# A change to a kernel

A Trainium2 kernel in raw Bass. Each change is traced through the code before it is run; then its result is given, and at the end why.

## The inputs

From the reference program:

~~~python
D_MODEL = 1024
BATCH = 1
SEQ = 256
DEPTH = 2
GRID_W = 64
CTX_LEN = 256
N_MIXERS = 4
DIFF_MIXER = 0
NA_MIXER = 1
GQA_MIXER = 2
CONV_MIXER = 3
HEAD_DIM = 64
ATTN_SCALE = HEAD_DIM ** -0.5
DIFF_HEADS = D_MODEL // (2 * HEAD_DIM)
NA_HEADS = D_MODEL // HEAD_DIM
NA_WR = 8
NA_WC = 16
NA_QC = 16
NA_KC = NA_QC + NA_WC
GQA_Q_HEADS = D_MODEL // HEAD_DIM
GQA_KV_HEADS = 4
GQA_GROUP = GQA_Q_HEADS // GQA_KV_HEADS
ROPE_THETA = 10000.0
Q_BLOCK = 128
CONV_WIDTH = 3
N_EXPERTS = 16
N_GROUPS = 4
GROUP_SIZE = N_EXPERTS // N_GROUPS
GROUP_SCORE_TOPK = 2
TOPK_GROUPS = 1
TOP_K = 2
EXPERT_FF = 512
NORM_EPS = 1e-6
NEG_INF = -1e30
kernel_name = 'hybrid_interleaved_diffusion_trunk_shared_router_moe'
_drawn_inputs = setup_inputs
def setup_inputs(seed: int = 0) -> dict:
    key = jax.random.key(seed)
    keys = iter(jax.random.split(key, 64))
    def nrm(shape, scale):
        return jax.random.normal(next(keys), shape, jnp.float32) * scale
    def gain(shape):
        return 1.0 + nrm(shape, 0.02)
    n_a, n_b, n_c, n_d = (len(range(m, DEPTH, N_MIXERS)) for m in range(N_MIXERS))
    d = D_MODEL
    fan = d ** -0.5
    return {
        'x': nrm((BATCH, SEQ, d), 1.0),
        'c': nrm((BATCH, d), 1.0),
        'ctx': nrm((BATCH, CTX_LEN, d), 1.0),
        'c_ctx': nrm((d,), 1.0),
        'ada_w': nrm((DEPTH, d, 6 * d), 0.5 * fan),
        'ada_b': nrm((DEPTH, 6 * d), 0.02),
        'norm1_g': gain((DEPTH, d)),
        'norm2_g': gain((DEPTH, d)),
        'final_norm_g': gain((d,)),
        'diff_w_qkv': nrm((n_a, d, 3 * d), fan),
        'diff_w_o': nrm((n_a, d, d), fan),
        'diff_lambda_q1': nrm((n_a, HEAD_DIM), 0.1),
        'diff_lambda_k1': nrm((n_a, HEAD_DIM), 0.1),
        'diff_lambda_q2': nrm((n_a, HEAD_DIM), 0.1),
        'diff_lambda_k2': nrm((n_a, HEAD_DIM), 0.1),
        'diff_subln_g': gain((n_a, 2 * HEAD_DIM)),
        'na_w_qkv': nrm((n_b, d, 3 * d), fan),
        'na_w_o': nrm((n_b, d, d), fan),
        'na_rpb': nrm((n_b, NA_HEADS, 2 * NA_WR - 1, 2 * NA_WC - 1), 0.1),
        'gqa_w_qkv': nrm((n_c, d, (GQA_Q_HEADS + 2 * GQA_KV_HEADS) * HEAD_DIM), fan),
        'gqa_w_o': nrm((n_c, GQA_Q_HEADS * HEAD_DIM, d), fan),
        'gqa_q_norm_g': gain((n_c, HEAD_DIM)),
        'gqa_k_norm_g': gain((n_c, HEAD_DIM)),
        'conv_w_in': nrm((n_d, d, 3 * d), fan),
        'conv_w': nrm((n_d, CONV_WIDTH, d), CONV_WIDTH ** -0.5),
        'conv_w_out': nrm((n_d, d, d), fan),
        'router_w': nrm((d, N_EXPERTS), fan),
        'router_bias': nrm((N_EXPERTS,), 0.01),
        'moe_w_gate': nrm((DEPTH, N_EXPERTS, d, EXPERT_FF), fan),
        'moe_w_up': nrm((DEPTH, N_EXPERTS, d, EXPERT_FF), fan),
        'moe_w_down': nrm((DEPTH, N_EXPERTS, EXPERT_FF, d), EXPERT_FF ** -0.5),
    }
def setup_inputs(seed=0):
    import zlib
    import numpy as np
    out = dict(_drawn_inputs(seed))
    spreads = {}
    factors = {'final_norm_g': 9.164, 'diff_subln_g': 3.757, 'na_rpb': 25.848}
    for name, (base, spread) in spreads.items():
        noise = np.random.default_rng([zlib.crc32(name.encode()), seed]).standard_normal(out[name].shape)
        drawn = base * np.exp(spread * noise) if base else spread * noise
        out[name] = jnp.asarray(drawn.astype(out[name].dtype))
    for name, factor in factors.items():
        out[name] = (out[name] * factor).astype(out[name].dtype)
    return out
~~~

## The kernel

This version passes the check below. Parts that the changes do not touch are left out, as marked.

~~~python
import math
from contextlib import ExitStack
import numpy as np
import concourse.bass as bass
from concourse import mybir
F32 = mybir.dt.float32
F32R = mybir.dt.float32r
I32 = mybir.dt.int32
ALU = mybir.AluOpType
ACT = mybir.ActivationFunctionType
X_AXIS = mybir.AxisListType.X
P = 128
D = 1024
KC = D // P
SEQ = 256
CTX = 256
LAYERS = 2
TILES = (SEQ + CTX) // P
CTX_TILES = CTX // P
GRID_W = 64
GRID_H = SEQ // GRID_W
HD = 64
# ... lines 23 to 26 left out
NA_WR, NA_WC = 8, 16
RPB_H, RPB_W = 2 * NA_WR - 1, 2 * NA_WC - 1
ROPE_THETA = 10000.0
LAMBDA_INIT = 0.8 - 0.6 * math.exp(-0.3 * 0)
N_EXP, N_GRP = 16, 4
GRP = N_EXP // N_GRP
FF = 512
# ... lines 34 to 46 stand in the diff
for _name, _n in CONST_PARTS:
    CONST_AT[_name] = (_at, _at + _n)
    _at += _n
CONST_COLS = _at
VEC_ROWS = {"c_ctx": (0, 8), "c": (8, 16), "norm1": (16, 32), "norm2": (32, 48), "subln": (48, 49)}
N_VEC = 49
def constants():
    t = np.zeros((P, CONST_COLS), np.float32)
    def put(name, a):
        lo, hi = CONST_AT[name]
        t[:, lo:hi] = a
    p = np.arange(P)
    put("ident", np.eye(P))
    mirrored = p // GRID_W * GRID_W + GRID_W - 1 - p % GRID_W
    put("mirror", mirrored[:, None] == p[None, :])
# ... lines 62 to 68 stand in the diff
    put("token", p[:, None] + P * np.arange(TILES) + 1)
    put("dest", p[:, None] + P * np.arange(2 * TILES) + 1)
    tok = np.arange(SEQ)
    inv = (np.float32(ROPE_THETA) ** (-np.arange(HD // 4, dtype=np.float32) / np.float32(HD // 4))).astype(np.float32)
# ... lines 73 to 83 left out
def build_trunk(nc, x, c, ctx, c_ctx, ada_w, ada_b, norm1_g, norm2_g, final_norm_g, diff_w_qkv, diff_w_o,
# ... lines 85 to 87 left out
    with ExitStack() as stack:
        def sb(name, shape, dt=F32):
            return stack.enter_context(nc.sbuf_tensor(name, shape, dt))
        def sem(name):
            return stack.enter_context(nc.semaphore(name))
        with ExitStack() as shared:
            def part(name, shape):
                return shared.enter_context(nc.sbuf_tensor(name, shape, F32R))
# ... lines 96 to 106 left out
        with nc.sbuf_tensor("expert_sets", [P, 2, 3, KC * STRIP], F32) as expert_sets:
# ... lines 108 to 113 left out
        cst = sb("cst", [P, CONST_COLS])
        resid = sb("resid", [P, TILES, D])
        qT = sb("qT", [P, KC, TILES * P])
        kT = sb("kT", [P, KC, TILES * P])
# ... lines 118 to 125 left out
        lam = sb("lam", [P, 8])
        subln = sb("subln", [P, 1])
        stat = sb("stat", [P, 4, 4 * DIFF_HEADS])
        att = sb("att", [P, 4, 8])
# ... lines 130 to 138 stand in the diff
        lam_in = val[:, 3, 0:4 * HD].rearrange("p (a b) -> p a b", b=HD)
        NORM_AT = {"1 of 0": 0, "sub": TILES, "2 of 0": TILES + 1, "1 of 1": 2 * TILES + 1, "2 of 1": 3 * TILES + 1}
        def norm_step(name):
            return NORM_AT[name] + 1
        def squares(name):
# ... lines 144 to 162 stand in the diff
        mod_dram = [nc.dram_tensor(f"mod_rows_{l}", [96, P], F32) for l in range(LAYERS)]
        def const(name, n=None):
            lo, hi = CONST_AT[name]
            return cst[:, lo:hi]
        ident = const("ident")
# ... lines 168 to 225 left out
        s_ch = [sem(f"choices_{l}") for l in range(LAYERS)]
        s_rk = [sem(f"ranks_{l}") for l in range(LAYERS)]
        s_oh = [sem(f"slot_marks_{l}") for l in range(LAYERS)]
# ... lines 229 to 253 stand in the diff
        QKV = [diff_w_qkv, na_w_qkv]
        WO = [diff_w_o, na_w_o]
        ADA, ADA_QKV, ADA_ATT, ATT_STEP = 12, 4, 16, 3
        qkv_jobs, strips, at = [], [], []
        slot_of_next = 0
        for l in range(LAYERS):
# ... lines 260 to 264 left out
            def add(kind, j, entry, slot=None):
# ... lines 266 to 270 left out
            def add_qkv(g, slot=None):
                last = max(n for n, (gg, _) in enumerate(jobs) if gg == g)
# ... lines 273 to 295 left out
        def before_in_slot(l, slot, j):
            return max((i for i in range(j) if strips[l][i][4] == slot), default=None)
        def expert_slot(l, w):
# ... lines 299 to 304 stand in the diff
        qkv_pos = []
        for l in range(LAYERS):
            gs = list(dict.fromkeys(g for g, _ in qkv_jobs[l]))
            qkv_pos.append([(gs.index(g), sum(gg == g for gg, _ in qkv_jobs[l][:n]), g not in
# ... lines 309 to 311 left out
        def split_wo(eng, l, j):
            st = at[l]["wo", j]
            for half in range(2):
                ks = slice(half * KC // 2, (half + 1) * KC // 2)
                if eng is nc.scalar:
                    wait_strip(eng, l, st)
                    eng.wait_ge(s_sc[l], len(units[l]))
                    eng.copy(wo_high[:, j, ks], strip(l, st)[:, ks]).then_inc(s_whi, 1)
                else:
                    eng.wait_ge(s_whi, HALF_STRIPS * l + 12 + 2 * j + half + 1)
                    eng.tensor_tensor(w_low[:, strips[l][st][4], ks], strip(l, st)[:, ks], wo_high[:, j, ks],
                                      ALU.subtract).then_inc(s_wlo, 1)
        def split_out(eng, l, m):
            t = TILES_OF[l][m]
            for half in range(2):
                ks, cols = slice(half * KC // 2, (half + 1) * KC // 2), slice(t * P, (t + 1) * P)
                if eng is nc.scalar:
                    eng.wait_ge(s_oc[l], 2 * m + half + 1)
# ... lines 330 to 367 left out
        STREAM_BANKS = [(0, 1, 2, 3), (2, 3, 6, 7)]
# ... lines 369 to 406 left out
        NT = [len(t) for t in TILES_OF]
# ... lines 408 to 410 left out
        block = stack.enter_context(nc.Block())
        @block.sync
        def _(sp):
# ... lines 414 to 422 left out
            def load_strip(l, j):
                src, g, _, _, slot = strips[l][j]
                last = before_in_slot(l, slot, j)
                if last is not None:
                    _, _, used, value, _ = strips[l][last]
                    sp.wait_ge(used, value)
                sp.dma_start(strip(l, j), src.rearrange("(k p) n -> p k n", p=P)[:, :, g * STRIP:(g + 1) * STRIP]) \
                    .then_inc(s_ld[l][slot], 16)
# ... lines 431 to 435 left out
            for i, v in enumerate((diff_lambda_q1, diff_lambda_k1, diff_lambda_q2, diff_lambda_k2)):
                sp.dma_start(lam_in[:, i, :], v.broadcast_to([P, HD])).then_inc(s_late, 16)
            sp.dma_start(rbias[:], router_bias.partition_broadcast(P)).then_inc(s_late, 16)
            sp.dma_start(rw[:], router_w.rearrange("(k p) e -> p k e", p=P)).then_inc(s_late, 16)
            def load_rows(l, targets):
                for dst, piece, s in targets:
                    src = bass.AP(mod_dram[l], (piece * KC * 2 + s) * P, [[0, P], [2 * P, KC], [1, P]])
                    sp.dma_start(dst.rearrange("p (k n) -> p k n", n=P), src).then_inc(s_rows, 16)
# ... lines 444 to 452 left out
                load_strip(0, j)
            def store_h(l, tiles):
                for n in tiles:
# ... lines 456 to 462 stand in the diff
                for w in ws:
                    _, _, used, value, _ = strips[l][before_in_slot(l, expert_slot(l, w), len(strips[l]))]
                    sp.wait_ge(used, value)
                    expert_weights(l, w, 0, 1)
            def load_experts(l):
                free = {0: [(s_we, 2 * NT[l])], 2: [(s_hst, 16 * NT[l]), (s_h2t, 2 * NT[l])], 1: [(s_lg, NT[l])]}
                for slot, waits in free.items():
                    w = [expert_slot(l, w) for w in range(3)].index(slot)
                    for used, value in waits:
                        sp.wait_ge(used[l], value)
                    sp.wait_ge(m_wl[l][w], 16)
                    expert_weights(l, w, 1, 0)
                for w in range(3):
                    sp.wait_ge(m_wl[l][w], 16)
                sp.wait_ge(m_wl[l][0], 32)
                sp.wait_ge(s_idx[l], 1)
# ... lines 479 to 496 stand in the diff
                    for k in range(2):
                        src = y_dram[l][k * TILES * P + m * P:k * TILES * P + (m + 1) * P, :]
                        sp.dma_start(val[:, 2 * (m % 2) + k], src).then_inc(s_yl[l][m % 2], 16)
# ... lines 500 to 503 left out
            first_expert(0, (0,))
            store_h(0, range(NT[0] - 1))
            first_expert(0, (1, 2))
# ... lines 507 to 514 stand in the diff
            for par in range(2):
                for h in range(NA_HEADS):
                    src = bass.AP(na_rpb.tensor, h * RPB_H * RPB_W + (NA_WR - 1 - 2 - par) * RPB_W + NA_WC - GRID_W,
                                  [[1, GRID_W], [RPB_W, 6], [1, GRID_W]])
                    sp.dma_start(bias[par * GRID_W:(par + 1) * GRID_W, h], src).then_inc(s_bias, 16)
# ... lines 520 to 528 left out
            _, n1 = load_experts(1)
# ... lines 530 to 533 left out
            sp.wait_ge(s_out, 16 * NT[1])
        @block.gpsimd
        def _(pool):
            def in_turn():
                pool.sem_inc(s_turn, 1)
            fills = [0]
            def fill(dst, value):
                fills[0] += 1
                pool.memset(dst, value).then_inc(s_set, 1)
                pool.wait_ge(s_set, fills[0])
            fill(cond[:], 0.0)
            fill(qT[HD:P], 0.0)
            fill(q_odd0[0:HD], 0.0)
            for l in range(LAYERS):
                pool.wait_ge(s_wm[l], 2 * NT[l])
# ... lines 549 to 600 stand in the diff
                    pool.wait_ge(s_small, 16 * VECTOR_LOADS)
                    pool.wait_ge(s_bias, 16 * 2 * NA_HEADS)
                    table = bias[:].rearrange("p h r c -> p (h r) c")
                    valid = const("valid").unsqueeze(1).to_broadcast([P, NA_HEADS * 6, GRID_W])
                    invalid = const("invalid").unsqueeze(1).to_broadcast([P, NA_HEADS * 6, GRID_W])
                    pool.tensor_tensor(table, table, valid, ALU.mult).then_inc(s_bias_done, 1)
                    pool.wait_ge(s_bias_done, 1)
                    pool.tensor_tensor(table, table, invalid, ALU.add).then_inc(s_bias_done, 1)
        @block.scalar
        def _(act):
            def square_rows(t, src, dst):
                act.activation(dst, src, ACT.Square, accum_out=stat[:, 0, t:t + 1]).then_inc(s_sq, 1)
            act.wait_ge(s_vec, 1)
            act.wait_ge(s_set, 1)
            for s in range(2):
                act.activation(cond[:, :, s], vec[:, 8 * s:8 * s + 8], ACT.Silu).then_inc(s_cond, 1)
            def copy_mod(a):
# ... lines 618 to 620 left out
                act.copy(mod_part(a), ps[:, mod_banks(a)[0]]).then_inc(s_adc, 1)
# ... lines 622 to 636 left out
            for l in range(LAYERS):
# ... lines 638 to 744 left out
                def turned_out(m):
# ... lines 746 to 748 left out
                    for hf in range(2):
                        act.wait_ge(s_ot[l], 2 * m + hf + 1)
                        dst = hT[:, 4 * hf:4 * hf + 4, t * P:(t + 1) * P]
                        src = ps[:, 4 + hf].rearrange("p (k t) -> p k t", t=P)
                        if l == 0:
                            act.activation(dst, src, ACT.Copy, scale=subln[:, 0:1]).then_inc(s_oc[l], 1)
                        else:
                            act.copy(dst, src).then_inc(s_oc[l], 1)
# ... lines 757 to 779 left out
                norm2(NT[l] - 1)
                turned_h(NT[l] - 1)
# ... lines 782 to 798 stand in the diff
                for m in range(2):
                    weigh_first(l, m)
# ... lines 801 to 810 left out
        def _(dve):
            steps = [0]
            def step(ins):
                steps[0] += 1
                ins.then_inc(s_v, 1)
                dve.wait_ge(s_v, steps[0])
# ... lines 817 to 820 left out
            tt, ts, stt = dve.tensor_tensor, dve.tensor_scalar, dve.scalar_tensor_tensor
# ... lines 822 to 865 left out
            for l in range(LAYERS):
# ... lines 867 to 1033 left out
                hi, lo = r3(3, nt * N_GRP, 2), r3(4, nt * N_GRP, 2)
# ... lines 1035 to 1060 left out
                step(tt(w4, rt[:, 8:10, 0:w], rt[:, 1, 0:w].unsqueeze(1).to_broadcast([P, 2, w]), ALU.mult))
                step(dve.tensor_reduce(wts[:, :, 0:nt], w4.rearrange("p i (a b) -> p i a b", b=N_EXP), X_AXIS, ALU.add))
                step(tt(rt[:, 6, 0:nt], wts[:, 0, 0:nt], wts[:, 1, 0:nt], ALU.add))
# ... lines 1064 to 1084 stand in the diff
                    step(tt(w4, rt[:, 2:4, 0:w], rt[:, 8 + k, 0:w].unsqueeze(1).to_broadcast([P, 2, w]), ALU.mult))
                    step(dve.tensor_reduce(rt[:, 13:15, nt * k:nt * (k + 1)],
                                           w4.rearrange("p i (a b) -> p i a b", b=N_EXP), X_AXIS, ALU.add))
                Q = 2 * nt
                slot = const("slot").unsqueeze(1).to_broadcast([P, Q, SLOTS])
                tt(oh_slot[:, 0:Q], slot, rt[:, 13, 0:Q].unsqueeze(2).to_broadcast([P, Q, SLOTS]), ALU.is_equal).then_inc(s_oh[l], 1)
                blk = const("block").unsqueeze(1).to_broadcast([P, Q, BLK_COLS])
                step(tt(oh_blk[:, 0, 0:Q], blk, rt[:, 14, 0:Q].unsqueeze(2).to_broadcast([P, Q, BLK_COLS]), ALU.is_equal))
# ... lines 1093 to 1122 stand in the diff
                for m in range(2):
                    add_experts(l, m)
                if l == 0:
                    for t in range(CTX_TILES):
                        norm1(1, t)
            dve.wait_ge(s_sq, squares("2 of 1") + 2 * NT[1] - 1)
# ... lines 1129 to 1132 left out
            for m, t in enumerate(TILES_OF[1]):
                stt(tokm[:, t], resid[:, t], stat[:, 3, t:t + 1], rows[:, 4], ALU.mult, ALU.mult).then_inc(s_fin, 1)
        @block.tensor
        def _(pe):
            def turn(dst, src, rows_n=P):
                return pe.transpose(dst, src, ident[0:rows_n, 0:rows_n])
# ... lines 1139 to 1141 left out
            turn(ps[:, 7, 0:N_VEC], vec_rows[0:N_VEC, :], N_VEC).then_inc(s_vec_t, 1)
            turn(ps[:, 7, P:P + 96], adab_rows[0:96, :], 96).then_inc(s_vec_t, 1)
# ... lines 1144 to 1146 left out
            def mod_products(a):
# ... lines 1148 to 1153 left out
                for k in range(KC):
                    q = 32 * (k % 4)
                    mm = pe.matmul(ps[q:q + 32, mod_banks(a)[0], :], cond[:, k, :], strip(0, at[0]["ada", a])[:, k, :],
# ... lines 1157 to 1169 left out
            for l in range(LAYERS):
# ... lines 1171 to 1349 left out
                def logits(m):
                    t = TILES_OF[l][m]
                    pe.wait_ge(s_h[l], m + 1)
                    for hf in range(2):
                        if m >= 1:
                            pe.wait_ge((s_h2A, s_h2D)[hf][l], m)
                        for k in range(4):
                            mm = turn(ps[:, 2 + hf, k * P:(k + 1) * P], tokm[:, t, (4 * hf + k) * P:(4 * hf + k + 1) * P])
# ... lines 1358 to 1363 left out
                    for k in range(KC):
                        mm = pe.matmul(ps[:, 6, m * N_EXP:(m + 1) * N_EXP], hT[:, k, t * P:(t + 1) * P], rw[:, k, :],
                                       start=(k == 0), stop=(k == KC - 1))
                    mm.then_inc(s_lg[l], 1)
# ... lines 1368 to 1376 left out
                pe.wait_ge(s_oc[l], 2 * NT[l])
                pe.wait_ge(s_ch[l], 1)
                nt = NT[l]
# ... lines 1380 to 1382 left out
                for j in range(nt):
                    later = both[:, j * N_EXP:(j + 1) * N_EXP].unsqueeze(1).to_broadcast([P, nt - j, N_EXP])
                    mm = pe.matmul(ps[:, 4, (j + 1) * N_EXP:w + N_EXP].rearrange("p (a b) -> p a b", b=N_EXP), ones, later,
                                   start=False, stop=(j == nt - 1))
                mm.then_inc(s_rk[l], 1)
                pe.wait_ge(s_oh[l], 2)
                for q in range(2 * nt):
                    for g in range(GROUPS):
                        mm = pe.matmul(ps[g * SLOTS:(g + 1) * SLOTS, 4, P:P + 2 * BLK_COLS].rearrange("p (i s) -> p i s", i=2),
# ... lines 1392 to 1441 stand in the diff
def kernel(**inputs):
    import concourse.bacc as bacc
    from concourse.bass_utils import run_bass_kernel_spmd
# ... lines 1445 to 1454 left out
~~~

## The check

Each version is built for the chip and then run in the instruction-level simulator with its race detector on. The run must end, and the outputs must be finite and agree with the reference within bounds. A version can fail by a data race, a semaphore race, a deadlock, NaN or inf, wrong values, a read of memory that it has not written, or a refusal by the build. The simulator fills memory that was never written with NaN and refuses most reads of bytes that still belong to an earlier tile.

## Change 1, to the kernel above

~~~diff
--- before.py
+++ after.py
@@ -34,13 +34,13 @@
 STRIP = 512
 NEG = 1e30
 NO_ROW = 100000
-SLOTS = 64
+SLOTS = 32
 GROUPS = P // SLOTS
 MAX_BLOCKS = N_EXP + (2 * (SEQ + CTX) - N_EXP) // SLOTS
-BLK_COLS = MAX_BLOCKS + 1
-LIMITS = 2 * (SEQ + CTX) // SLOTS // 2
+BLK_COLS = MAX_BLOCKS + 3
+ROUND = 1.5 * 2.0 ** 23
 TILES_OF = [list(range(TILES)), list(range(CTX_TILES, TILES))]
-CONST_PARTS = [("ident", P), ("mirror", P), ("before", P), ("slot", SLOTS), ("half", 1), ("limit", LIMITS), ("block", BLK_COLS), ("rev_expert", N_EXP),
+CONST_PARTS = [("ident", P), ("mirror", P), ("before", P), ("slot", SLOTS), ("half", 1), ("block", BLK_COLS), ("rev_expert", N_EXP),
                ("rev_group", N_GRP), ("token", TILES), ("dest", 2 * TILES), ("cos", 2 * 32), ("sin", 2 * 32),
                ("valid", GRID_W), ("invalid", GRID_W)]
 CONST_AT, _at = {}, 0
@@ -62,7 +62,6 @@
     put("before", p[:, None] < p[None, :])
     put("slot", np.broadcast_to(np.arange(SLOTS), (P, SLOTS)))
     put("half", (p // SLOTS)[:, None] - GROUPS)
-    put("limit", np.broadcast_to(SLOTS * np.arange(LIMITS), (P, LIMITS)))
     put("block", np.broadcast_to(np.arange(BLK_COLS), (P, BLK_COLS)))
     put("rev_expert", np.broadcast_to(N_EXP - np.arange(N_EXP), (P, N_EXP)))
     put("rev_group", np.broadcast_to(N_GRP - np.arange(N_GRP), (P, N_GRP)))
@@ -130,9 +129,9 @@
         zeros = cond[:, 0, 2:2 + N_EXP]
         wts = sb("wts", [P, 2, TILES])
         slot_idx = sb("slot_idx", [P, 2 * BLK_COLS], I32)
-        plan = sb("plan", [1, 1 + N_EXP], I32)
-        gather_idx = sb("gather_idx", [P, 1], I32)
-        scatter_idx = sb("scatter_idx", [P, 1], I32)
+        plan = sb("plan", [1, 2 + N_EXP], I32)
+        gather_idx = sb("gather_idx", [P, 2], I32)
+        scatter_idx = sb("scatter_idx", [P, 2], I32)
         ps = stack.enter_context(nc.psum_tensor("ps", [P, 8, 512], F32))
         vec_rows = val[:, 1, 0:P]
         adab_rows = val[:, 2, 0:P]
@@ -144,19 +143,19 @@
             return NORM_AT[name] + (name == "1 of 0")
         FG = FF // GROUPS
         DG = D // GROUPS
-        blk_in = qT[:, 0, :]
-        blk_inT = qT[:, 1, :].rearrange("p (k t) -> p k t", t=P)
+        blk_in = [qT[:, 0, b * DG:(b + 1) * DG] for b in range(2)]
+        blk_inT = qT[:, 1, 0:DG].rearrange("p (k s) -> p k s", s=SLOTS)
         blk_silu = qT[:, 2, 0:FG]
         blk_act = qT[:, 3, 0:FG]
-        blk_actT = qT[:, 4, 0:FG].rearrange("p (k t) -> p k t", t=P)
-        blk_out = kT[:, 0, :]
+        blk_actT = qT[:, 4, 0:FG].rearrange("p (k s) -> p k s", s=SLOTS)
+        blk_out = [kT[:, 0, b * DG:(b + 1) * DG] for b in range(2)]
         q_odd0 = bias[:].rearrange("p h r c -> p (h r c)")[:, 0:KC * TILES * P].rearrange("p (k t) -> p k t", k=KC)
         last_gate0 = [bias[:].rearrange("p h r c -> p (h r c)")[:, s * D:(s + 1) * D] for s in range(2)]
         oh_slot = kT[:, 2, :].rearrange("p (q s) -> p q s", s=SLOTS)
-        oh_blk = kT[:, 3:5, :].rearrange("p a b -> p (a b)").rearrange("p (i q s) -> p i q s", i=2, s=BLK_COLS)
-        above = kT[:, 4, :]
+        oh_blk = kT[:, 3:5, :].rearrange("p a b -> p (a b)")[:, 0:4 * TILES * BLK_COLS] \
+            .rearrange("p (i q s) -> p i q s", i=2, s=BLK_COLS)
         rt = kT[:, 5:7, :].rearrange("p a b -> p (a b)").rearrange("p (i w) -> p i w", w=TILES * N_EXP)
-        slot_tab = rt[:, 0, 0:2 * BLK_COLS]
+        slot_tab = rt[:, 0:2, :].rearrange("p i w -> p (i w)")[:, 0:2 * BLK_COLS]
         ones = kT[:, 1, 0:P]
         h_dram = [nc.dram_tensor(f"h_rows_{l}", [TILES * P, D], F32).ap() for l in range(LAYERS)]
         y_dram = [nc.dram_tensor(f"expert_rows_{l}", [2 * TILES * P, D], F32).ap() for l in range(LAYERS)]
@@ -229,25 +228,23 @@
         s_tab = [sem(f"slot_table_{l}") for l in range(LAYERS)]
         s_idx = [sem(f"plan_ready_{l}") for l in range(LAYERS)]
         m_wl = [[sem(f"expert_{w}_loaded_{l}") for w in ("gate", "up", "down")] for l in range(LAYERS)]
-        m_gt = [sem(f"block_gates_{l}") for l in range(LAYERS)]
-        m_up = [sem(f"block_ups_{l}") for l in range(LAYERS)]
+        m_gu = [sem(f"block_gates_ups_{l}") for l in range(LAYERS)]
         m_dn = [sem(f"block_downs_{l}") for l in range(LAYERS)]
         m_xt = [sem(f"block_in_turned_{l}") for l in range(LAYERS)]
-        m_xc = [sem(f"block_in_copied_{l}") for l in range(LAYERS)]
         m_si = [sem(f"block_silu_{l}") for l in range(LAYERS)]
         m_ac = [sem(f"block_act_{l}") for l in range(LAYERS)]
         m_at = [sem(f"block_act_turned_{l}") for l in range(LAYERS)]
-        m_ae = [sem(f"block_act_turned_copied_{l}") for l in range(LAYERS)]
         m_y = [sem(f"block_out_{l}") for l in range(LAYERS)]
         m_ix = [sem(f"block_indices_{l}") for l in range(LAYERS)]
-        m_ga = [sem(f"block_gathered_{l}") for l in range(LAYERS)]
-        m_sc = [sem(f"block_scattered_{l}") for l in range(LAYERS)]
+        m_ga = [[sem(f"block_gathered_{l}_{b}") for b in range(2)] for l in range(LAYERS)]
+        m_sc = [[sem(f"block_scattered_{l}_{b}") for b in range(2)] for l in range(LAYERS)]
         s_yl = [[sem(f"expert_rows_loaded_{l}_{b}") for b in range(2)] for l in range(LAYERS)]
         s_cb = [sem(f"combined_{l}") for l in range(LAYERS)]
         s_fg = sem("final_gain_loaded")
         s_fms, s_frt = sem("final_mean_squares"), sem("final_roots")
         s_turn = sem("pool_turns")
         s_turn_sp = sem("sp_turns")
+        s_turn_pe = sem("pe_turns")
         s_fin = sem("final_ready")
         s_out = sem("out_stored")
         s_ld = [[sem(f"strip_loaded_{l}_{s}") for s in range(3)] for l in range(LAYERS)]
@@ -299,6 +296,11 @@
             return (strips[l][-1][4] + 1 + w) % 3
         def expert_strip(l, w, which):
             return expert_sets[:, which, expert_slot(l, w), :].rearrange("p (k n) -> p k n", n=D if w == 2 else STRIP)
+        def gate_and_up(l, which, k, g):
+            lo, hi = sorted((expert_slot(l, 0), expert_slot(l, 1)))
+            return expert_sets[:, which, lo:hi + 1:hi - lo, k * STRIP + g * FG:k * STRIP + (g + 1) * FG]
+        def gate_first(l):
+            return expert_slot(l, 0) < expert_slot(l, 1)
         def wait_strip(eng, l, j):
             slot = strips[l][j][4]
             eng.wait_ge(s_ld[l][slot], 16 * sum(entry[4] == slot for entry in strips[l][:j + 1]))
@@ -456,7 +458,7 @@
                     sp.wait_ge(s_h[l], n + 1)
                     sp.dma_start(h_dram[l][n * P:(n + 1) * P, :], tokm[:, TILES_OF[l][n]]).then_inc(s_hst[l], 16)
             def expert_weights(l, w, e, which):
-                w_dram = (moe_w_gate, moe_w_up, moe_w_down)[w][l].rearrange("e (k p) n -> e p k n", p=P)
+                w_dram = (moe_w_gate, moe_w_up, moe_w_down)[w][l].rearrange("e (p k) n -> e p k n", p=P)
                 sp.dma_start(expert_strip(l, w, which), w_dram[bass.ds(e, 1)].rearrange("a p k n -> p (a k) n")) \
                     .then_inc(m_wl[l][w], 16)
             def first_expert(l, ws):
@@ -479,18 +481,19 @@
                 with sp.Fori(0, (N_EXP - 2) // 2) as i:
                     for which in (1, 0):
                         e = 2 * i + (3 - which)
-                        blocks = sp.value_load(plan[0:1, bass.ds(e - 1, 1)], min_val=0, max_val=MAX_BLOCKS)
-                        for w, used in enumerate((m_gt, m_up, m_dn)):
+                        blocks = sp.value_load(plan[0:1, bass.ds(e - 1, 1)], min_val=1, max_val=MAX_BLOCKS)
+                        for w, used in enumerate((m_gu, m_gu, m_dn)):
                             sp.wait_ge(m_wl[l][(w + 1) % 3], e * 16 + 16 * (w == 2))
                             sp.sem_inc(s_turn_sp, 1)
-                            sp.wait_ge(used[l], blocks + 1)
+                            sp.wait_ge(used[l], blocks + (w == 2))
                             expert_weights(l, w, e, which)
                 for w in range(3):
                     sp.wait_ge(m_wl[l][w], 16 * N_EXP)
-                return (sp.value_load(plan[0:1, N_EXP - 1:N_EXP], min_val=0, max_val=MAX_BLOCKS),
-                        sp.value_load(plan[0:1, N_EXP:], min_val=1, max_val=MAX_BLOCKS))
-            def load_expert_rows(l, n):
-                sp.wait_ge(m_sc[l], n * 16 + 32)
+                return (sp.value_load(plan[0:1, N_EXP - 1:N_EXP], min_val=1, max_val=MAX_BLOCKS),
+                        sp.value_load(plan[0:1, N_EXP + 1:], min_val=N_EXP // 2, max_val=(MAX_BLOCKS + 1) // 2))
+            def load_expert_rows(l, pairs):
+                for b in range(2):
+                    sp.wait_ge(m_sc[l][b], pairs * 16 + 16 + 16 * b)
                 for m, t in enumerate(TILES_OF[l]):
                     if m >= 2:
                         sp.wait_ge(s_cb[l], m - 1)
@@ -507,8 +510,8 @@
             store_h(0, range(NT[0] - 1, NT[0]))
             sp.wait_ge(s_modD, 32)
             ring_blocks, n0 = load_experts(0)
-            for j, used in enumerate((m_gt, m_up, m_dn)):
-                sp.wait_ge(used[0], ring_blocks + 1)
+            for j, used in enumerate((m_gu, m_gu, m_dn)):
+                sp.wait_ge(used[0], ring_blocks + (j == 2))
                 load_strip(1, j)
             load_expert_rows(0, n0)
             sp.wait_ge(s_cb[0], NT[0])
@@ -549,52 +552,69 @@
                 fill(ones, 1.0)
                 h_rows = h_dram[l][0:NT[l] * P].rearrange("n (g f) -> (n g) f", g=GROUPS)
                 made = y_dram[l].rearrange("n (g f) -> (n g) f", g=GROUPS)
-                pool.memset(blk_in, 0.0).then_inc(m_ix[l], 1)
+                pool.memset(qT[:, 0, :], 0.0).then_inc(m_ix[l], 1)
                 pool.wait_ge(m_ix[l], 1)
                 pool.wait_ge(s_idx[l], 1)
-                n = pool.value_load(plan[0:1, N_EXP:], min_val=1, max_val=MAX_BLOCKS)
+                pairs = pool.value_load(plan[0:1, N_EXP + 1:], min_val=N_EXP // 2, max_val=(MAX_BLOCKS + 1) // 2)
                 last_row, last_made = pool.to_reg(GROUPS * NT[l] * P - 1), pool.to_reg(GROUPS * 2 * TILES * P - 1)
-                pool.tensor_copy(gather_idx[:], slot_idx[:, 0:1]).then_inc(m_ix[l], 1)
+                def gather(b):
+                    pool.indirect_dma_start(blk_in[b], None, h_rows,
+                                            bass.IndirectOffsetOnAxis(ap=gather_idx[:, b:b + 1], axis=0),
+                                            bounds_check=last_row, oob_is_err=False).then_inc(m_ga[l][b], 16)
+                def scatter(b):
+                    pool.indirect_dma_start(made, bass.IndirectOffsetOnAxis(ap=scatter_idx[:, b:b + 1], axis=0), blk_out[b],
+                                            None, bounds_check=last_made, oob_is_err=False).then_inc(m_sc[l][b], 16)
+                pool.tensor_copy(gather_idx[:], slot_idx[:, 0:2]).then_inc(m_ix[l], 1)
                 pool.wait_ge(m_ix[l], 2)
                 pool.wait_ge(s_hst[l], 16 * NT[l])
-                pool.indirect_dma_start(blk_in, None, h_rows, bass.IndirectOffsetOnAxis(ap=gather_idx[:], axis=0),
-                                        bounds_check=last_row, oob_is_err=False).then_inc(m_ga[l], 16)
-                pool.memset(blk_out, 0.0).then_inc(m_ix[l], 1)
+                for b in range(2):
+                    gather(b)
+                pool.memset(kT[:, 0, :], 0.0).then_inc(m_ix[l], 1)
                 pool.wait_ge(m_ix[l], 3)
-                pool.tensor_copy(scatter_idx[:], slot_idx[:, BLK_COLS:BLK_COLS + 1]).then_inc(m_ix[l], 1)
-                pool.wait_ge(m_ix[l], 4)
-                pool.indirect_dma_start(made, bass.IndirectOffsetOnAxis(ap=scatter_idx[:], axis=0), blk_out, None,
-                                        bounds_check=last_made, oob_is_err=False).then_inc(m_sc[l], 16)
-                with pool.Fori(0, n) as i:
-                    pool.wait_ge(m_ga[l], i * 16 + 16)
-                    pool.wait_ge(m_xt[l], i + 1)
+                pool.tensor_copy(scatter_idx[:, 1:2], slot_idx[:, 2 * BLK_COLS - 1:2 * BLK_COLS]).then_inc(m_ix[l], 1)
+                pool.tensor_copy(scatter_idx[:, 0:1], slot_idx[:, 2 * BLK_COLS - 1:2 * BLK_COLS]).then_inc(m_ix[l], 1)
+                pool.wait_ge(m_ix[l], 5)
+                for b in (1, 0, 1):
+                    scatter(b)
+                for b in range(2):
+                    pool.wait_ge(m_xt[l], b + 1)
+                    pool.tensor_copy(gather_idx[:, b:b + 1], slot_idx[:, b + 2:b + 3]).then_inc(m_ix[l], 1)
+                    pool.wait_ge(m_ix[l], b + 6)
                     in_turn()
-                    pool.tensor_copy(gather_idx[:], slot_idx[:, bass.ds(i + 1, 1)]).then_inc(m_ix[l], 1)
-                    pool.wait_ge(m_ix[l], i * 2 + 5)
+                    gather(b)
+                with pool.Fori(1, pairs) as j:
+                    for b in range(2):
+                        pool.wait_ge(m_xt[l], 2 * j + b + 1)
+                        in_turn()
+                        pool.tensor_copy(gather_idx[:, b:b + 1], slot_idx[:, bass.ds(2 * j + b + 2, 1)]).then_inc(m_ix[l], 1)
+                        pool.wait_ge(m_ix[l], 4 * j + 2 * b + 4)
+                        in_turn()
+                        gather(b)
+                        pool.wait_ge(m_sc[l][b], j * 16 + 16 * b)
+                        in_turn()
+                        pool.tensor_copy(scatter_idx[:, b:b + 1], slot_idx[:, bass.ds(2 * j + b + BLK_COLS - 2, 1)]) \
+                            .then_inc(m_ix[l], 1)
+                        pool.wait_ge(m_ix[l], 4 * j + 2 * b + 5)
+                        in_turn()
+                        pool.wait_ge(m_y[l], 2 * j + b)
+                        in_turn()
+                        scatter(b)
+                for b in range(2):
+                    pool.wait_ge(m_sc[l][b], pairs * 16 + 16 * b)
                     in_turn()
-                    pool.indirect_dma_start(blk_in, None, h_rows, bass.IndirectOffsetOnAxis(ap=gather_idx[:], axis=0),
-                                            bounds_check=last_row, oob_is_err=False).then_inc(m_ga[l], 16)
-                    pool.wait_ge(m_sc[l], i * 16 + 16)
+                    pool.tensor_copy(scatter_idx[:, b:b + 1], slot_idx[:, bass.ds(2 * pairs + b + BLK_COLS - 2, 1)]) \
+                        .then_inc(m_ix[l], 1)
+                    pool.wait_ge(m_ix[l], 4 * pairs + b + 4)
                     in_turn()
-                    pool.tensor_copy(scatter_idx[:], slot_idx[:, bass.ds(i + BLK_COLS, 1)]).then_inc(m_ix[l], 1)
-                    pool.wait_ge(m_ix[l], i * 2 + 6)
-                    pool.wait_ge(m_y[l], i + 1)
+                    pool.wait_ge(m_y[l], 2 * pairs + b)
                     in_turn()
-                    pool.indirect_dma_start(made, bass.IndirectOffsetOnAxis(ap=scatter_idx[:], axis=0), blk_out, None,
-                                            bounds_check=last_made, oob_is_err=False).then_inc(m_sc[l], 16)
-                pool.wait_ge(m_sc[l], n * 16 + 16)
-                in_turn()
-                pool.tensor_copy(scatter_idx[:], slot_idx[:, bass.ds(n + BLK_COLS, 1)]).then_inc(m_ix[l], 1)
-                pool.wait_ge(m_ix[l], n * 2 + 5)
-                pool.wait_ge(m_y[l], n + 1)
-                in_turn()
-                pool.indirect_dma_start(made, bass.IndirectOffsetOnAxis(ap=scatter_idx[:], axis=0), blk_out, None,
-                                        bounds_check=last_made, oob_is_err=False).then_inc(m_sc[l], 16)
+                    scatter(b)
                 if l == 0:
-                    pool.wait_ge(m_dn[0], n + 1)
-                    pool.wait_ge(m_xt[0], n + 1)
-                    pool.wait_ge(m_xc[0], n + 1)
-                    pool.wait_ge(m_ga[0], n * 16 + 16)
+                    pool.wait_ge(m_dn[0], 2 * pairs + 1)
+                    pool.wait_ge(m_xt[0], 2 * pairs + 1)
+                    pool.wait_ge(m_at[0], 2 * pairs + 1)
+                    for b in range(2):
+                        pool.wait_ge(m_ga[0][b], pairs * 16 + 16)
                     in_turn()
                     fill(qT[0:HD, :, 0:CTX], 0.0)
                     fill(qT[HD:P, :, CTX:], 0.0)
@@ -782,17 +802,22 @@
                 act.wait_ge(s_lg[l], NT[l])
                 act.activation(rt[:, 0, 0:NT[l] * N_EXP], ps[:, 6, 0:NT[l] * N_EXP], ACT.Exp, scale=-1.0).then_inc(s_le[l], 1)
                 act.wait_ge(s_idx[l], 1)
-                n = act.value_load(plan[0:1, N_EXP:], min_val=1, max_val=MAX_BLOCKS)
-                def block_inT():
-                    act.copy(blk_inT, ps[:, 2].rearrange("p (k t) -> p k t", t=P)).then_inc(m_xc[l], 1)
-                act.wait_ge(m_xt[l], 1)
-                block_inT()
-                with act.Fori(0, n) as i:
-                    act.wait_ge(m_gt[l], i + 2)
-                    act.wait_ge(m_ac[l], i + 1)
-                    act.activation(blk_silu, ps[:, 0, 0:FG], ACT.Silu).then_inc(m_si[l], 1)
-                    act.wait_ge(m_xt[l], i + 2)
-                    block_inT()
+                pairs = act.value_load(plan[0:1, N_EXP + 1:], min_val=N_EXP // 2, max_val=(MAX_BLOCKS + 1) // 2)
+                def copy_block_out(b):
+                    act.copy(blk_out[b], ps[:, 5, 0:DG]).then_inc(m_y[l], 1)
+                gate = ps[:, 0, 0:FG] if gate_first(l) else ps[:, 0, FG:2 * FG]
+                with act.Fori(0, pairs) as j:
+                    act.activation(att[:, 0, 3:4], att[:, 0, 0:1], ACT.Silu)
+                    for b in range(2):
+                        act.wait_ge(m_gu[l], 2 * j + b + 1)
+                        act.wait_ge(m_ac[l], 2 * j + b + 1)
+                        act.activation(blk_silu, gate, ACT.Silu).then_inc(m_si[l], 1)
+                        act.wait_ge(m_dn[l], 2 * j + b + 1)
+                        act.wait_ge(m_sc[l][1 - b], 16 * j + 16)
+                        copy_block_out(1 - b)
+                act.wait_ge(m_dn[l], 2 * pairs + 1)
+                act.wait_ge(m_sc[l][1], 16 * pairs + 16)
+                copy_block_out(1)
                 if l == 0:
                     for half in range(2):
                         split_weights(act, 1, 0, half)
@@ -1064,21 +1089,19 @@
                 step(dve.reciprocal(rt[:, 7, 0:nt], rt[:, 6, 0:nt]))
                 step(tt(wts[:, :, 0:nt], wts[:, :, 0:nt], rt[:, 7, 0:nt].unsqueeze(1).to_broadcast([P, 2, nt]), ALU.mult))
                 dve.wait_ge(s_rk[l], 1)
-                limits = CONST_AT["limit"][0]
-                def count_limits(dst, src, first, op):
-                    last = NT[l] * P // SLOTS
-                    c, b = src.shape[-1], last - first
-                    lim = cst[:, limits + first:limits + last].unsqueeze(1).to_broadcast([P, c, b])
-                    tmp = above[:, 0:c * b].rearrange("p (a b) -> p a b", b=b)
-                    step(tt(tmp, src.unsqueeze(2).to_broadcast([P, c, b]), lim, op))
-                    step(dve.tensor_reduce(dst, tmp, X_AXIS, ALU.add))
+                def rounded(dst, src, off):
+                    step(ts(dst, src, 1.0 / SLOTS, off, ALU.mult, ALU.add))
+                    step(ts(dst, dst, ROUND, None, ALU.add))
                 total = ps[:, 4, w:w + N_EXP]
                 nb, cum, base = rt[:, 5, 0:N_EXP], rt[:, 6, 0:N_EXP], rt[:, 7, 0:N_EXP]
-                count_limits(nb, total, 0, ALU.is_gt)
+                off = (SLOTS - 1) / (2 * SLOTS)
+                rounded(nb, total, off)
+                step(ts(nb, nb, -ROUND, 1.0, ALU.add, ALU.max))
                 step(dve.tensor_tensor_scan(cum, nb, zeros, 0.0, ALU.add, ALU.add))
                 step(tt(base, cum, nb, ALU.subtract))
                 rank, full = ps[:, 4, 0:w], rt[:, 3, 0:w]
-                count_limits(full, rank, 1, ALU.is_ge)
+                rounded(full, rank, -off)
+                step(ts(full, full, -ROUND, None, ALU.add))
                 step(stt(rt[:, 2, 0:w], full, -float(SLOTS), rank, ALU.mult, ALU.add))
                 step(tt(r3(3), r3(3), base.unsqueeze(1).to_broadcast([P, nt, N_EXP]), ALU.add))
                 for k in range(2):
@@ -1093,30 +1116,39 @@
                 here = oh_blk[:, 0, 0:Q].rearrange("p (k m) s -> p k m s", m=nt)
                 rows_to = oh_blk[:, 1, 0:Q].rearrange("p (k m) s -> p k m s", m=nt)
                 dest = const("dest").rearrange("p (k m) -> p k m", m=TILES)[:, :, 0:nt]
-                step(dve.memset(oh_blk[:, 1, 0:Q, 0:1], 0.0))
-                step(tt(rows_to[:, :, :, 1:], here[:, :, :, :-1], dest.unsqueeze(3).to_broadcast([P, 2, nt, BLK_COLS - 1]),
-                        ALU.mult))
+                step(tt(rows_to, here, dest.unsqueeze(3).to_broadcast([P, 2, nt, BLK_COLS]), ALU.mult))
                 token = const("token")[:, 0:nt].unsqueeze(1).unsqueeze(3)
                 tt(here, here, token.to_broadcast([P, 2, nt, BLK_COLS]), ALU.mult).then_inc(s_oh[l], 1)
-                step(dve.tensor_copy(plan[:, 1:], cum[0:1]))
+                half_n = rt[0:1, 8, 0:1]
+                step(ts(half_n, cum[0:1, N_EXP - 1:], 0.5, 0.25, ALU.mult, ALU.add))
+                step(ts(half_n, half_n, ROUND, None, ALU.add))
+                step(ts(half_n, half_n, -ROUND, None, ALU.add))
+                step(dve.tensor_copy(plan[:, 1:1 + N_EXP], cum[0:1]))
+                step(dve.tensor_copy(plan[:, 1 + N_EXP:], half_n))
                 dve.wait_ge(s_tab[l], 1)
                 tab = ps[:, 4, P:P + 2 * BLK_COLS]
                 step(ts(slot_tab, tab, 0.0, float(NO_ROW), ALU.is_equal, ALU.mult))
                 step(ts(slot_tab, slot_tab, const("half"), None, ALU.add))
                 sync(stt(slot_idx[:], tab, float(GROUPS), slot_tab, ALU.mult, ALU.add), s_idx[l])
-                n = dve.value_load(plan[0:1, N_EXP:], min_val=1, max_val=MAX_BLOCKS)
+                pairs = dve.value_load(plan[0:1, N_EXP + 1:], min_val=N_EXP // 2, max_val=(MAX_BLOCKS + 1) // 2)
+                up = ps[:, 0, FG:2 * FG] if gate_first(l) else ps[:, 0, 0:FG]
+                def turn_block_in(b):
+                    dve.transpose(blk_inT, blk_in[b].rearrange("p (j k) -> p k j", k=KC)).then_inc(m_xt[l], 1)
                 dve.sem_inc(m_ac[l], 1)
-                dve.sem_inc(m_y[l], 1)
-                with dve.Fori(0, n) as i:
-                    dve.wait_ge(m_si[l], i + 1)
-                    dve.wait_ge(m_up[l], i + 2)
-                    dve.wait_ge(m_at[l], i + 1)
-                    tt(blk_act, ps[:, 1, 0:FG], blk_silu, ALU.mult).then_inc(m_ac[l], 1)
-                    dve.wait_ge(m_at[l], i + 2)
-                    dve.tensor_copy(blk_actT, ps[:, 4, 0:FG].rearrange("p (k t) -> p k t", t=P)).then_inc(m_ae[l], 1)
-                    dve.wait_ge(m_dn[l], i + 2)
-                    dve.wait_ge(m_sc[l], i * 16 + 32)
-                    dve.tensor_copy(blk_out, ps[:, 5]).then_inc(m_y[l], 1)
+                dve.sem_inc(m_at[l], 1)
+                dve.wait_ge(m_ga[l][0], 16)
+                turn_block_in(0)
+                with dve.Fori(0, pairs) as j:
+                    for b in range(2):
+                        dve.wait_ge(m_ga[l][1 - b], 16 * j + 16 + 16 * b)
+                        dve.wait_ge(m_gu[l], 2 * j + b + 1)
+                        turn_block_in(1 - b)
+                        dve.wait_ge(m_si[l], 2 * j + b + 1)
+                        dve.wait_ge(m_at[l], 2 * j + b + 1)
+                        tt(blk_act, up, blk_silu, ALU.mult).then_inc(m_ac[l], 1)
+                        dve.wait_ge(m_ac[l], 2 * j + b + 2)
+                        dve.wait_ge(m_dn[l], 2 * j + b + 1)
+                        dve.transpose(blk_actT, blk_act.rearrange("p (j k) -> p k j", k=FF // P)).then_inc(m_at[l], 1)
                 if l == 0:
                     for half in range(2):
                         split_weights(dve, 1, 0, half)
@@ -1392,50 +1424,60 @@
                                        oh_slot[:, q], oh_blk[:, :, q], start=(q == 0), stop=(q == 2 * nt - 1),
                                        skip_group_check=True)
                 mm.then_inc(s_tab[l], 1)
-                def turn_block(gathered):
-                    pe.wait_ge(m_ga[l], gathered)
-                    for k in range(DG // P):
-                        mm = turn(ps[:, 2, k * P:(k + 1) * P], blk_in[:, k * P:(k + 1) * P])
-                    mm.then_inc(m_xt[l], 1)
                 def block_products(bank, n_out, lhs_T, n_chunks, weights):
                     for k in range(n_chunks):
-                        g_in, c = k // (n_chunks // GROUPS), k % (n_chunks // GROUPS)
                         for g in range(GROUPS):
-                            mm = pe.matmul(ps[g * SLOTS:(g + 1) * SLOTS, bank, 0:n_out],
-                                           lhs_T[:, c, g_in * SLOTS:(g_in + 1) * SLOTS],
-                                           weights[:, k, g * n_out:(g + 1) * n_out],
+                            mm = pe.matmul(ps[g * SLOTS:(g + 1) * SLOTS, bank, 0:n_out], lhs_T[:, k, :], weights(k, g),
                                            start=(k == 0), stop=(k == n_chunks - 1), skip_group_check=True)
                     return mm
+                def gates_ups(i, which):
+                    pe.wait_ge(m_xt[l], i + 1)
+                    pe.wait_ge(m_ac[l], i + 1)
+                    block_products(0, 2 * FG, blk_inT, KC, lambda k, g: gate_and_up(l, which, k, g)).then_inc(m_gu[l], 1)
+                def downs(i, which):
+                    pe.wait_ge(m_at[l], i + 2)
+                    pe.wait_ge(m_y[l], i + 1)
+                    down = expert_strip(l, 2, which)
+                    block_products(5, DG, blk_actT, FF // P, lambda k, g: down[:, k, g * DG:(g + 1) * DG]).then_inc(m_dn[l], 1)
+                def loaded(ws, value):
+                    for w in ws:
+                        pe.wait_ge(m_wl[l][w], value)
                 pe.wait_ge(s_idx[l], 1)
-                n = pe.value_load(plan[0:1, N_EXP:], min_val=1, max_val=MAX_BLOCKS)
-                for count in (m_gt, m_up, m_dn, m_at):
-                    pe.sem_inc(count[l], 1)
-                turn_block(16)
-                def block_of(e, which, i):
-                    pe.wait_ge(m_xc[l], i + 1)
-                    pe.wait_ge(m_wl[l][0], e * 16 + 16)
-                    block_products(0, FG, blk_inT, KC, expert_strip(l, 0, which)).then_inc(m_gt[l], 1)
-                    pe.wait_ge(m_wl[l][1], e * 16 + 16)
-                    block_products(1, FG, blk_inT, KC, expert_strip(l, 1, which)).then_inc(m_up[l], 1)
-                    turn_block(i * 16 + 32)
-                    pe.wait_ge(m_ac[l], i + 2)
-                    for k in range(FG // P):
-                        mm = turn(ps[:, 4, k * P:(k + 1) * P], blk_act[:, k * P:(k + 1) * P])
-                    mm.then_inc(m_at[l], 1)
-                    pe.wait_ge(m_ae[l], i + 1)
-                    pe.wait_ge(m_wl[l][2], e * 16 + 16)
-                    pe.wait_ge(m_y[l], i + 1)
-                    block_products(5, DG, blk_actT, FF // P, expert_strip(l, 2, which)).then_inc(m_dn[l], 1)
-                with pe.Fori(0, N_EXP // 2) as pair:
+                pairs = pe.value_load(plan[0:1, N_EXP + 1:], min_val=N_EXP // 2, max_val=(MAX_BLOCKS + 1) // 2)
+                n = pe.value_load(plan[0:1, N_EXP:N_EXP + 1], min_val=N_EXP, max_val=MAX_BLOCKS)
+                end = pe.value_load(plan[0:1, 1:2], min_val=1, max_val=MAX_BLOCKS)
+                pe.sem_inc(m_dn[l], 1)
+                loaded((0, 1), 16)
+                gates_ups(0, 1)
+                with pe.If(1 < end):
+                    loaded((2,), 16)
+                    with pe.Fori(1, end) as i:
+                        gates_ups(i, 1)
+                        downs(i - 1, 1)
+                def expert(e, which):
+                    first = pe.value_load(plan[0:1, bass.ds(e, 1)], min_val=1, max_val=MAX_BLOCKS)
+                    end = pe.value_load(plan[0:1, bass.ds(e + 1, 1)], min_val=1, max_val=MAX_BLOCKS)
+                    loaded((0, 1), e * 16 + 16)
+                    gates_ups(first, which)
+                    loaded((2,), e * 16)
+                    downs(first - 1, 1 - which)
+                    with pe.If(first + 1 < end):
+                        loaded((2,), e * 16 + 16)
+                        pe.sem_inc(s_turn_pe, 1)
+                        with pe.Fori(first + 1, end) as i:
+                            gates_ups(i, which)
+                            downs(i - 1, which)
+                with pe.Fori(0, N_EXP // 2 - 1) as pair:
                     for odd in range(2):
-                        e = 2 * pair + odd
-                        first = pe.value_load(plan[0:1, bass.ds(e, 1)], min_val=0, max_val=MAX_BLOCKS)
-                        end = pe.value_load(plan[0:1, bass.ds(e + 1, 1)], min_val=0, max_val=MAX_BLOCKS)
-                        with pe.If(first < end):
-                            with pe.Fori(first, end) as i:
-                                block_of(e, 1 - odd, i)
-                pe.wait_ge(m_xc[l], n + 1)
-                pe.wait_ge(m_y[l], n + 1)
+                        expert(2 * pair + 1 + odd, odd)
+                expert(N_EXP - 1, 0)
+                loaded((2,), 16 * N_EXP)
+                downs(n - 1, 0)
+                for count in (m_gu, m_dn):
+                    pe.matmul(ps[0:SLOTS, 7, 0:SLOTS], blk_actT[:, 0, :], blk_actT[:, 0, :], start=True, stop=True) \
+                        .then_inc(count[l], 1)
+                pe.wait_ge(m_ac[l], 2 * pairs + 1)
+                pe.wait_ge(m_y[l], 2 * pairs + 1)
 _INS = ["x", "c", "ctx", "c_ctx", "ada_w", "ada_b", "norm1_g", "norm2_g", "final_norm_g", "diff_w_qkv", "diff_w_o",
         "diff_lambda_q1", "diff_lambda_k1", "diff_lambda_q2", "diff_lambda_k2", "diff_subln_g",
         "na_w_qkv", "na_w_o", "na_rpb", "router_w", "router_bias", "moe_w_gate", "moe_w_up", "moe_w_down"]
~~~

### Trace

1. Hunks in order.
- Constants: SLOTS 32, so GROUPS 4, MAX_BLOCKS 16+1008//32=47, BLK_COLS 50. LIMITS goes and ROUND comes.
- The "limit" table is removed.
- `plan` is [1,18]; the gather and scatter indices get two columns.
- Views: two `blk_in` and two `blk_out` of 256 columns, 32-wide `blk_inT` and `blk_actT`, `slot_tab` over two rows of `rt`.
- Semaphores: `m_gu` replaces `m_gt` and `m_up`; `m_xc` and `m_ae` go; `m_ga` and `m_sc` split per buffer; `s_turn_pe` is new.
- `gate_and_up` and `gate_first` are new.
- SP: weights laid out "(p k)", new waits, `load_expert_rows` takes pairs.
- Pool: a loop over pairs with double buffers.
- ACT: silu, and copies of bank 5 to `blk_out`.
- DVE: rounding, the pair count, 32x32 transposes.
- PE: gate and up in bank 0, down in bank 5, two closing matmuls into bank 7.

2. Sizes. `oh_blk` needs 4*4*50=800 of 1024 columns. `slot_tab` needs 100 of 128. The table in bank 4 ends at 128+100=228 of 512. `oh_slot` needs 8*32=256 of 512. All fit.

3. Does the rounding give ceil and floor? Count 32q+r gives q+r/32+31/64: r=0 rounds to q, r=1 is q+.516 and r=31 is q+1.453, both to q+1. Adding 1.5*2^23 has a unit of one, and fp32 is stored between the instructions. `full` with -31/64 gives q for r=0 and r=31. An empty expert gets one block through max with 1, within 47 blocks. `half_n`: n=46 gives 23.25 to 23, n=47 gives 23.75 to 24. The arithmetic holds.

4. Do features and weights line up? Partition 32g+s of `blk_in` holds columns 256g..256g+255 of token s. VectorE transposes 32x32 blocks, as the Trainium skill's page on VectorE says, so partition 32g+j, chunk k receives feature 256g+8j+k = 8p+k. `"e (p k) n -> e p k n"` places row 8p+k there. For the act, 128g+4j+k = 4p+k agrees with the down weights. Values line up. The moving operand [P,2,128] against an output of [32,256] has equal element counts; whether the builder wants equal ranks is not printed.

5. Weight reuse. Even experts sit in set 1, odd in set 0; `expert(2 * pair + 1 + odd, odd)` agrees. For e=2, `plan[1]` is the block count of expert 0: `m_gu >= blocks` covers its gate and up products, and `m_dn >= blocks+1` covers its downs, as `m_dn` starts from one `sem_inc`. At e=15 `plan[14]` covers experts 0 to 13. Closed.

6. Indices. Gathers read columns 0,1, then 2,3, then 2j+b+2, ending at 2*pairs+1 <= 49. Scatters read BLK_COLS+2(j-1)+b, the right block, ending at 97. The dummy scatters use column 99, always an empty block, hence out of bounds. In bounds throughout.

7. Pool counts. `m_ix`: 1, 2, 3, 5 after both copies, 6, 7; at j=1 8, 9, 10, 11, matching 4j+2b+4 and +5. The end gives 4*pairs+4 and +5. Correct.

8. The `blk_out` handshake. `for b in (1, 0, 1): scatter(b)` puts two scatters of `blk_out[1]` in flight, with no wait between, both adding 16 to `m_sc[l][1]`. ACT at j=0, b=0 does `act.wait_ge(m_sc[l][1 - b], 16 * j + 16)`, that is `m_sc[l][1] >= 16`, then `copy_block_out(1)` writes `blk_out[1]`. The third scatter still has that buffer as source. Is it ordered some other way? ACT's other waits here are `m_gu >= 1`, `m_ac >= 1` and `m_dn >= 1`. `m_dn` comes from `pe.sem_inc`; `m_gu` follows `gates_ups(0)`, which needs `m_xt >= 1`, which DVE issues after `m_ga[l][0] >= 16`. That gather precedes the scatters on Pool. None of these follows a scatter. So nothing orders the third scatter's read before ACT's write. The skill's page on DMA adds that two DMAs sharing a semaphore can fill one another's count, so even 16 does not prove the first has finished. All its destinations are out of bounds, so the result would not change, but the source access is unordered.

9. Is it repaired later? j=1, b=0 waits 32, which covers both dummies; j=2 waits 48, covering block 1's scatter. Buffer 0 waits 16 at j=0, its single dummy, then 32. Only the j=0 write is uncovered, and it occurs in every run, whatever the routing.

10. The closing matmuls. Both read `blk_actT[:, 0, :]`, which is `qT[:, 4, 0:32]`; the first increments `m_gu`, the second `m_dn`. For n=46, pairs=23: `m_dn` is 1+46=47 after the last downs. Pool waits `m_dn[0] >= 47`, met before either closing matmul, then `fill(qT[0:HD, :, 0:CTX], 0.0)` writes those columns. `m_xt`, `m_at`, `m_ga`, `m_y` and `m_sc` do not follow the closing matmuls either. For n=47, pairs=24: the fill needs 49, which does cover both. But DVE's padding block waits `m_gu >= 48` (first closing matmul) and `m_dn >= 48` (last downs), then transposes into `blk_actT` while the second closing matmul may still read it. Either parity leaves accesses unordered, though in time the even case is far apart.

11. PSUM. Bank 0: the next gates wait `m_ac >= i+1`, after both ACT and DVE have read. Can ACT's silu meet DVE's read of `up` in bank 0? DVE waits `m_si >= 2j+b+1`, so no. Bank 5: downs wait `m_y >= i+1`, and ACT's copy waits `m_dn`. Its first copy reads what layer work left in bank 5, columns 0 to 255, turned output, finite. Sound.

12. Progress. DVE at b=0 waits gather 1 and `m_gu >= 1`, turns block 1, then waits `m_si`, fed by ACT after `m_gu` and `m_ac`. PE's `gates_ups(1)` needs `m_xt >= 2` and `m_ac >= 2`, both coming; `downs(0)` needs `m_at >= 2` and `m_y >= 1`, coming. For odd n the closing matmuls supply `m_gu` 48 and `m_dn` 49, which ACT needs. No cycle.

13. Weighing. The arithmetic, layout and counts of progress hold. The first fault met is ACT's first write of `blk_out[1]` against the second dummy scatter of that buffer, unordered on every input; the closing matmuls' reads come later. The same wait could be reported as a semaphore race, being met by two DMAs' increments, but the bytes touched make a data race the likelier report. A pass would need the detector to ignore the source of a scatter with no row in bounds, and the later pair too. The forecast is a data race.

Verdict before the run: it fails with a data race (chance of passing: 29 in 100).

### Result

The version failed with a semaphore race.

~~~text
SemaphoreRace: Activation (I-1505) waits for semaphore $227 block_scattered_0_1 >= 16, which can be met by Pool (I-543) (incremented it to 16) and also by Pool (I-545) (incremented it to 32): on hardware the wait may pass after either.
~~~

## Trying a fix

Step 8: `I-543` and `I-545` are likely the two `scatter(1)` dummies on `$227`, and `I-1505` is ACT's first wait for 16. The second belongs after ACT's first `m_y` increment, as in the loop. Step 10's closing reads are moved to `ident`.

~~~diff
--- before.py
+++ after.py
@@ -575,6 +575,9 @@
                 pool.tensor_copy(scatter_idx[:, 0:1], slot_idx[:, 2 * BLK_COLS - 1:2 * BLK_COLS]).then_inc(m_ix[l], 1)
                 pool.wait_ge(m_ix[l], 5)
-                for b in (1, 0, 1):
+                for b in (1, 0):
                     scatter(b)
+                pool.wait_ge(m_y[l], 1)
+                in_turn()
+                scatter(1)
                 for b in range(2):
                     pool.wait_ge(m_xt[l], b + 1)
@@ -1475,5 +1478,5 @@
                 downs(n - 1, 0)
                 for count in (m_gu, m_dn):
-                    pe.matmul(ps[0:SLOTS, 7, 0:SLOTS], blk_actT[:, 0, :], blk_actT[:, 0, :], start=True, stop=True) \
+                    pe.matmul(ps[0:SLOTS, 7, 0:SLOTS], ident[:, 0:SLOTS], ident[:, 0:SLOTS], start=True, stop=True) \
                         .then_inc(count[l], 1)
                 pe.wait_ge(m_ac[l], 2 * pairs + 1)
~~~

ACT's wait for 16 now counts only the first dummy; the second follows ACT's copy, so neither increment nor read overlaps it. Totals stay the same. The new Pool wait needs only block 0's gather and products, already under way, so no cycle appears. With `ident`, the closing matmuls read bytes that neither the fill nor DVE rewrites. A fault in left-out lines, or an order between PE increments that the detector does not credit, remains the risk. Chance of passing: 73 in 100.

The patched version passed the check.

The run confirms that the patched version passes the check, though it was not run on a chip. The second dummy's increment and read now come after ACT's wait and copy, a cure; the `ident` hunk was not tested alone. `needs only block 0's gather and products` is false: ACT's copy also waits for its silu and the first dummy. The refilling gathers now wait for that chain too; the second dummy could follow them, before Pool's loop (not run). `Totals stay the same` holds for `m_sc`, but the added `in_turn()` raises `s_turn` by one per layer; no printed line waits for `s_turn`.

## Why change 1 failed

For a wait for at least a count, an increment that it does not count, but that can meet it in a counted one's place, must come after the wait or after the increments that it counted. The message applies this rule, and the Trainium skill's page on DMA gives the reason: engines finish independently. The first two increments of `m_sc[0][1]` are those of the two `scatter(1)` dummies, and nothing orders the second after the first or after ACT's wait for 16. Before the change there was one dummy, and Pool waited for the previous scatter before issuing the next.

On a chip the wait could pass early, but both scatters use an empty column whose indices lie beyond `last_made`, and the later waits for 32 cover both. By the code no row is stored, so only the checker objects (not run).

The trace in hindsight. Step 8 reached the right lines and even cited the shared-semaphore warning. The error is step 13, which ranked the report by "the bytes touched". It assumed that ACT's write would be flagged before the wait in front of it. The wait comes first in ACT's own order, and the check lists a semaphore race as a failure by itself; putting those two facts together pointed to a semaphore race before the run.

The unordered write that step 8 described also follows from the code, but the message does not report it.

Step 10's second fault follows from the printed waits, but no run reported it. The patched version does not have it: those matmuls read `ident[:, 0:SLOTS]`.

The recounts in steps 6, 7 and 9 hold.

To carry over. When several increments go to one semaphore, as when a change primes a double buffer with DMAs, check each wait below the full total: an increment that it does not count, but that can meet it in a counted one's place, must be ordered after the wait or after the increments that it counts. If one that can meet the wait in a counted one's place is ordered after neither, the wait is a semaphore race in itself, whatever accesses it guards.
